# A change to a kernel

A Trainium2 kernel in raw Bass. Each change is traced through the code before it is run; then its result is given, and at the end why.

## The inputs

From the reference program:

~~~python
D_MODEL = 2048
BATCH = 1
SEQ = 256
DEPTH = 2
PLE_DIM = 256
D_A = D_MODEL // 2
A_GROUPS = 8
CONV_A_WIDTH = 31
D_B = D_MODEL // 2
RG_HEADS = 8
RG_HEAD_DIM = D_B // RG_HEADS
CONV_B_WIDTH = 4
RG_C = 8.0
SB_HEADS = 16
SB_HEAD_DIM = D_MODEL // SB_HEADS
BLOCK_Q = 128
D_FF = 4 * D_MODEL
N_EVEN = (DEPTH + 1) // 2
N_ODD = DEPTH // 2
EPS = 1e-6
D_IN_REC = 2 * D_A + 2 * D_B
kernel_name = "hybrid_conformer_rglru_stickbreaking_trunk"
_drawn_inputs = setup_inputs
def setup_inputs(seed: int = 0) -> dict:
    key = jax.random.key(seed)
    ks = jax.random.split(key, 32)
    f32 = jnp.float32
    nrm = lambda k, shape, fan_in: jax.random.normal(k, shape, f32) * (fan_in ** -0.5)
    gain = lambda k, shape: 1.0 + 0.05 * jax.random.normal(k, shape, f32)
    small = lambda k, shape: 0.02 * jax.random.normal(k, shape, f32)
    a_c = jax.random.uniform(ks[16], (N_EVEN, D_B), f32, 0.9, 0.999)
    a0 = a_c ** (1.0 / RG_C)
    rg_lambda = jnp.log(a0) - jnp.log1p(-a0)
    return {
        "x": jax.random.normal(ks[0], (BATCH, SEQ, D_MODEL), f32),
        "p": jax.random.normal(ks[1], (DEPTH, BATCH, SEQ, PLE_DIM), f32),
        "norm_mix_g": gain(ks[2], (DEPTH, D_MODEL)),
        "norm_mlp_g": gain(ks[3], (DEPTH, D_MODEL)),
        "norm_ple_g": gain(ks[4], (DEPTH, D_MODEL)),
        "norm_f_g": gain(ks[5], (D_MODEL,)),
        "w_in_rec": nrm(ks[6], (N_EVEN, D_MODEL, D_IN_REC), D_MODEL),
        "conv_a_w": nrm(ks[7], (N_EVEN, CONV_A_WIDTH, D_A), CONV_A_WIDTH),
        "conv_a_b": small(ks[8], (N_EVEN, D_A)),
        "ln_a_g": gain(ks[9], (N_EVEN, D_A)),
        "ln_a_b": small(ks[10], (N_EVEN, D_A)),
        "conv_b_w": nrm(ks[11], (N_EVEN, CONV_B_WIDTH, D_B), CONV_B_WIDTH),
        "conv_b_b": small(ks[12], (N_EVEN, D_B)),
        "w_rg_a": nrm(ks[13], (N_EVEN, RG_HEADS, RG_HEAD_DIM, RG_HEAD_DIM), RG_HEAD_DIM),
        "b_rg_a": small(ks[14], (N_EVEN, D_B)),
        "w_rg_x": nrm(ks[15], (N_EVEN, RG_HEADS, RG_HEAD_DIM, RG_HEAD_DIM), RG_HEAD_DIM),
        "b_rg_x": small(ks[17], (N_EVEN, D_B)),
        "rg_lambda": rg_lambda,
        "w_out_rec": nrm(ks[18], (N_EVEN, D_A + D_B, D_MODEL), D_A + D_B),
        "w_qkv": nrm(ks[19], (N_ODD, D_MODEL, 3 * D_MODEL), D_MODEL),
        "w_o_attn": nrm(ks[20], (N_ODD, D_MODEL, D_MODEL), D_MODEL),
        "w_mlp_up": nrm(ks[21], (DEPTH, D_MODEL, D_FF), D_MODEL),
        "w_mlp_down": nrm(ks[22], (DEPTH, D_FF, D_MODEL), D_FF),
        "w_ple_proj": nrm(ks[23], (DEPTH, PLE_DIM, D_MODEL), PLE_DIM),
        "w_ple_gate": nrm(ks[24], (DEPTH, D_MODEL, D_MODEL), D_MODEL),
    }
def setup_inputs(seed=0):
    import zlib
    import numpy as np
    out = dict(_drawn_inputs(seed))
    spreads = {}
    factors = {'norm_ple_g': 7.326, 'conv_a_b': 3.157, 'ln_a_b': 6.832, 'b_rg_a': 52.824, 'b_rg_x': 29.04}
    for name, (base, spread) in spreads.items():
        noise = np.random.default_rng([zlib.crc32(name.encode()), seed]).standard_normal(out[name].shape)
        drawn = base * np.exp(spread * noise) if base else spread * noise
        out[name] = __import__('jax').numpy.asarray(drawn.astype(out[name].dtype))
    for name, factor in factors.items():
        out[name] = (out[name] * factor).astype(out[name].dtype)
    return out
~~~

## The kernel

This version passes the check below. Parts that the changes do not touch are left out, as marked.

~~~python
from contextlib import ExitStack
import concourse.bass as bass
from concourse import mybir
P = 128
D = 2048
T = 256
DA = D // 2
DB = D // 2
CA = 31
CB = 4
DH = 128
NT = D // P
NG = D // T
NRAW = 4
NSPL = 8
# ... lines 16 to 24 left out
G_REC, C_REC = 0, 2
C_RG = 16
G_GLU, C_GLU = 8, 34
G_OUTB, C_OUTB = 16, 66
G_PLE0, C_PLE0 = 24, 82
# ... lines 30 to 40 left out
TAPS_PE = (18, 18, 18, 12)
def taps_upto(pair):
    return sum(TAPS_PE[:pair])
# ... lines 44 to 50 stand in the diff
def sums(m):
    return sum(1 for k in SUMMED if k < m and k % NSPL == m % NSPL)
GAIN = 0
# ... lines 54 to 63 left out
def trunk(nc, xT, pT, par, w_in, w_rg_a, w_rg_x, w_out, w_qkv, w_o, w_up, w_down, w_proj, w_gate, outT):
    with ExitStack() as ctx:
        def sb(name, shape, dt=F32):
            return ctx.enter_context(nc.sbuf_tensor(name, shape, dt))
        def sem(name):
            return ctx.enter_context(nc.semaphore(name))
# ... lines 70 to 72 left out
        cross = sb("cross", [P, 2, T])
        tv = sb("tv", [P, 2, T])
        nacc = sb("nacc", [P, T])
        rB = sb("rB", [P, T])
        rC = sb("rC", [P, 2])
        params = sb("params", [P, NPAR])
        lamc = sb("lamc", [P, 8])
        nlamc = sb("nlamc", [P, 8])
        small = sb("small", [P, 4, 8])
        onesD = sb("onesD", [P, P])
        onesA = sb("onesA", [P, P])
        epsb = sb("epsb", [P, 1])
# ... lines 85 to 88 left out
        with nc.sbuf_tensor("glu", [P, 8, PAD_A + T], F32) as glu, \
                nc.sbuf_tensor("xrp", [P, 2, XRP], F32) as xrp, \
                nc.sbuf_tensor("rest", [P, 8 * 2 * T - 8 * (PAD_A + T) - 2 * XRP], F32), \
                nc.sbuf_tensor("rg", [P, 8, 2, T], F32) as rg:
            pass
        XB = sb("XB", [P, NT, 2, T], F32R)
        with nc.sbuf_tensor("qk0", [P, 2, 2, 2, T], F32R) as qk0, nc.sbuf_tensor("v0", [P, 2, 2, T], F32R) as v0, \
                nc.sbuf_tensor("te", [P, 2, 384], F32) as te:
            pass
        pp = sb("pp", [P, NT, T])
        with nc.sbuf_tensor("wrg", [P, 2, 4, 2, 256], F32R) as wrg:
            pass
        with nc.sbuf_tensor("mlt", [P, 8, T], F32) as mlt, nc.sbuf_tensor("dec", [P, 8, T], F32) as dec:
            pass
        with nc.sbuf_tensor("y", [P, 8, T], F32) as y, nc.sbuf_tensor("y2", [P, T], F32) as y2, \
                nc.sbuf_tensor("dg", [P, NDG, P], F32) as dg, nc.sbuf_tensor("ident", [P, P], F32) as ident:
# ... lines 105 to 107 left out
        tl = sb("tl", [P, 2, 384])
        ws = sb("ws", [P, 2, 2, 384], F32R)
        qk, vv = (qk0, qk1), (v0, v1)
        ps = ctx.enter_context(nc.psum_tensor("ps", [P, 4, 512], F32))
        Z = ctx.enter_context(nc.psum_tensor("Z", [P, 2, 512], F32))
        O = ctx.enter_context(nc.psum_tensor("O", [P, 2, 512], F32))
# ... lines 114 to 122 left out
        half_done = sem("half_done")
        half_cross = sem("half_cross")
        half_step = sem("half_step")
        half_scaled = sem("half_scaled")
# ... lines 127 to 132 stand in the diff
        res_ready = sem("res_ready")
        sq_ready = sem("sq_ready")
        res_hi = sem("res_hi")
        sq_folded = sem("sq_folded")
        res_tiles = sem("res_tiles")
        nacc_clear = sem("nacc_clear")
        stat_ready = sem("stat_ready")
        root_ready = sem("root_ready")
        rstd_ready = sem("rstd_ready")
# ... lines 142 to 164 left out
        ln_stat = sem("ln_stat")
        ln_act = sem("ln_act")
        ln_vec = sem("ln_vec")
# ... lines 168 to 186 left out
        att_tiles = sem("att_tiles")
        out_scaled = sem("out_scaled")
        out_ready = sem("out_ready")
# ... lines 190 to 205 left out
        def bcast(ap, n):
            return ap.unsqueeze(1).broadcast_to([P, n, ap.shape[-1]])
# ... lines 208 to 213 left out
        def _(sp):
# ... lines 215 to 255 left out
            def load_x(k):
                t0, t1 = ((0, 2), (2, 4), (4, 8), (8, 12), (12, 16))[k]
# ... lines 258 to 306 left out
            for q, (t0, t1) in enumerate(OUT_PIECES):
                sp.wait_ge(out_ready, q + 1)
                sp.dma_start(outT[t0 * P:t1 * P, :].rearrange("(t p) n -> p t n", p=P),
                             h[:, t0:t1, :]).then_inc(stored, 16)
            sp.wait_ge(stored, 64)
        @block.gpsimd
        def _(pool):
            pool.memset(onesD[:, :], 1.0 / D)
            pool.memset(onesA[:, :], 1.0 / DA)
            pool.memset(epsb[:, :], EPS)
# ... lines 317 to 319 left out
            pool.memset(tl[:, 0, 0:P], -1.0)
            pool.memset(tl[:, 1, 0:P], 1.0).then_inc(consts_ready, 1)
            pool.wait_ge(consts_ready, 1)
            pool.affine_select(out=tl[:, 0, P:2 * P], in_=tl[:, 0, 0:P], compare_op=ALU.is_ge, fill=0.0, base=0,
                               pattern=[[-1, P]], channel_multiplier=1)
            pool.affine_select(out=ident[:, :], in_=y2[:, 0:P], compare_op=ALU.is_equal, fill=0.0, base=0,
                               pattern=[[-1, P]], channel_multiplier=1)
            pool.affine_select(out=mask[:, :], in_=tl[:, 1, 0:P], compare_op=ALU.is_gt, fill=0.0, base=0,
                               pattern=[[1, P]], channel_multiplier=-1).then_inc(consts_ready, 1)
            for n, m in enumerate(SUMMED):
# ... lines 330 to 335 stand in the diff
                c, w = slice(o * P, (o + 1) * P), spl[:, m % NSPL, :, :, :]
                if tokens_out:
                    pe.matmul(ps[:, b + o, :], x[:, kt, 0, c], w[:, q, :, :], start=start, stop=False)
                else:
                    pe.matmul(ps[:, b + o, :], w[:, q, 0, c], x[:, kt, :, :], start=start, stop=False)
            def lo_product(b, m, q, o, x, kt, stop, tokens_out):
                c, w = slice(o * P, (o + 1) * P), spl[:, m % NSPL, :, :, :]
                if tokens_out:
                    return pe.matmul(ps[:, b + o, 0:256], x[:, kt, 1, c], w[:, q, 0, :], start=False, stop=stop)
                return pe.matmul(ps[:, b + o, 0:256], w[:, q, 1, c], x[:, kt, 0, :], start=False, stop=stop)
            def chunk(b, m, it, x, kt0, first, last, tokens_out=False, releases=1):
                lo_there(pe, m, it)
                for q in range(4):
                    for o in range(2):
                        hi_product(b, m, q, o, x, kt0 + q, first and q == 0, tokens_out)
                    for o in range(2):
                        mm = lo_product(b, m, q, o, x, kt0 + q, last and q == 3, tokens_out)
                mm.then_inc(chunk_used, releases)
            def whole(g, gi, m, it, x, tiles=None):
# ... lines 355 to 364 left out
                for j in range(4):
                    lo_there(pe, m + j, it)
                    for q in range(4):
                        for o in range(2):
                            mm = lo_product(b, m + j, q, o, x, 4 * j + q, j == 3 and q == 3, False)
                    mm.then_inc(chunk_used, 1)
# ... lines 371 to 375 left out
            def small_gemm(g, m, x, tiles, rows, mid=None):
                pe.wait_ge(sum_ready, g - 1 if g == G_GLU else g - 2 if g - G_GLU < 3 else g - 3)
                for j, row in enumerate(rows):
# ... lines 379 to 383 left out
                    for q in range(4):
                        for o in range(2):
                            w = [spl[:, (m + j) % NSPL, q, k, o * P:(o + 1) * P] for k in range(2)]
                            mm = three(g, o, w, [x[:, row + q, k, :] for k in range(2)], j == 0 and q == 0 and o == 0,
# ... lines 388 to 413 left out
            def stats(n, columns=False):
                pe.wait_ge(sq_folded, 16 * (n + 1))
                if n > 0:
                    pe.wait_ge(rstd_ready, n)
                mm = pe.matmul(Z[:, 0, 0:256], onesD[:, :], nacc[:, :], start=True, stop=True)
                if columns:
                    for t in range(2):
                        mm = pe.matmul(Z[:, 0, 256 + t:257 + t], nacc[:, t * P:(t + 1) * P], onesD[:, 0:1],
                                       start=False, stop=True, skip_group_check=True)
                mm.then_inc(stat_ready, 1)
            def after_res(f):
                return [(res_tiles, f + 2 * j + 2) for j in range(4)]
            def ple(g, m, layer, units):
                for u in units:
# ... lines 428 to 430 left out
                    for k in range(2):
                        x = [spl[:, m % NSPL, 2 * layer + k, j, :] for j in range(2)]
                        for o in range(2):
                            w = [spl[:, c % NSPL, 2 * k + u % 2, j, o * P:(o + 1) * P] for j in range(2)]
                            mm = three(g + u, o, w, x, k == 0 and o == 0, k == 1)
# ... lines 436 to 439 left out
            def scores(pr, i, s):
# ... lines 441 to 444 left out
                for e in range(2):
                    for kt, cols, qs in ((0, slice(0, 256), slice(0, 256)), (1, slice(256, 384), slice(P, 256))):
                        kc = slice(kt * P, (kt + 1) * P)
                        for n, (kh, qh) in enumerate(((0, 0), (0, 1), (1, 0))):
                            mm = pe.matmul(Z[:, e, cols], k[:, e, kh, kc], q[:, e, qh, qs],
                                           start=(n == 0 and kt == 0), stop=False, skip_group_check=True)
                mm.then_inc(z_ready, 1)
            def suffix_sums(pr, i):
                pe.wait_ge(soft_split, i * 2 + (pr + 1))
                for e in range(2):
                    for hl in range(2):
                        pe.matmul(Z[:, e, 0:384], ngtri[:, :], ws[:, e, hl, 0:384],
                                  start=False, stop=False, skip_group_check=True)
                        mm = pe.matmul(Z[:, e, P:256], ngone[:, :], ws[:, e, hl, 256:384],
                                       start=False, stop=(hl == 1), skip_group_check=True)
                mm.then_inc(logw_ready, 1)
            def values(pr, i, s):
# ... lines 462 to 466 left out
                for e in range(2):
                    hc = slice(e * P, (e + 1) * P)
                    for kt, cols, wc in ((0, slice(0, 256), slice(0, 256)), (1, slice(P, 256), slice(256, 384))):
                        for n, (vh, wh) in enumerate(((0, 0), (0, 1), (1, 0))):
                            mm = pe.matmul(O[:, e, cols], v[:, kt, vh, hc], ws[:, e, wh, wc],
                                           start=(n == 0 and kt == 0), stop=(n == 2 and kt == 1),
                                           skip_group_check=True)
                mm.then_inc(o_ready, 1)
# ... lines 475 to 500 left out
            def by_halves(g, m, x):
                b = 2 * (g % 2)
                pe.wait_ge(sum_ready, g - 1)
                for o in range(2):
                    c = slice(o * P, (o + 1) * P)
# ... lines 506 to 518 stand in the diff
                    for s in range(2):
                        whole(g + s, i * 2, m + 4 * s, i, x)
                if halves:
# ... lines 522 to 524 left out
            first_pair(G_REC, 0, XA, after_res(0))
            def rg_head(pair, j):
# ... lines 527 to 530 left out
                B, x = (Z, O)[pair % 2][:, j, :], XB[:, 8 + 2 * pair + j, :, :]
                for a in range(2):
                    w = wrg[:, a, pair, :, j * P:(j + 1) * P]
                    for n, (wh, xh) in enumerate(((0, 0), (0, 1), (1, 0))):
                        mm = pe.matmul(B[:, a * T:(a + 1) * T], w[:, wh, :], x[:, xh, :], start=(a == 0 and n == 0),
                                       stop=(a == 1 and n == 2), skip_group_check=True)
                mm.then_inc(rg_done, 1)
# ... lines 538 to 552 left out
            def conv(pair, part, parts):
                if part == 0 and pair == 0:
                    pe.wait_ge(rg_act, 6)
                if part == 0:
                    pe.wait_ge(glu_ready, pair + 1)
                if part == 0 and pair >= 2:
                    pe.wait_ge(conv_taken, pair - 1)
                n = TAPS_PE[pair]
                for k in range(part * n // parts, (part + 1) * n // parts):
                    tap = taps_upto(pair) + k
                    pe.wait_ge(dg_ready, tap + 1)
                    pe.matmul(O[:, pair % 2, 0:256], dg[:, tap % NDG, :], glu[:, bass.ds(pair * 2 + 1, 1), k:k + T],
                              start=(k == 0), stop=(k == n - 1), skip_group_check=True).then_inc(dg_used, 1)
# ... lines 566 to 568 left out
            for c in range(1, 4):
                small_gemm(G_GLU + 2 * c, C_GLU + 8 * c, XA, None, rows, None if c == 1 else lambda: conv(c - 2, 2, 3))
                small_gemm(G_GLU + 2 * c + 1, C_GLU + 8 * c + 4, XA, None, rows, lambda: conv(c - 1, 0, 3))
                conv(c - 1, 1, 3)
# ... lines 573 to 580 stand in the diff
            ple(G_PLE0, C_PLE0, 0, range(8))
            for s in range(NG):
                small_gemm(G_OUTA + s, C_OUTA + 2 * s, XB, [(ya_tiles, 1), (ya_tiles, 2)], (0, 4))
            mlp(G_MLP0, C_MLP0, XA, XB, 8, 1, 0)
            after_norm(G_GATE0, C_GATE0, XA, 16, 2)
            def pair(s, i, first):
                g, m = G_QKV + 3 * s, C_QKV + 12 * s
                if first:
                    first_pair(g, m, XB, after_res(24), lambda: stats(3, columns=True))
# ... lines 590 to 600 left out
            ple(G_PLE1, C_PLE1, 1, range(8))
            suffix_sums(7, 0)
# ... lines 603 to 609 stand in the diff
                return act.activation(out, in_, ACT.Copy, scale=scale)
            def split(m, it=0):
                if m < CHUNKS:
                    act.wait_ge(raw_landed[m % NRAW], it * (16 * 8 // NRAW) + 16 * (m // NRAW + 1))
                    if counts(m - NSPL + 1, it):
                        act.wait_ge(chunk_used, it * 8 + (m - NSPL + 1))
                    copy(spl[:, m % NSPL, :, 0, :], raw[:, m % NRAW, :, :]).then_inc(hi_ready, 1)
                    if m in SUMMED:
                        copy(spl[:, m % NSPL, :, 1, :], raw[:, m % NRAW, :, :], -1.0).then_inc(neg_ready, 1)
            def period(m, it, k=4):
                for q in range(k):
                    split(m + NSPL + q, it)
            def split_rg(j):
                m = C_RG + j
                act.wait_ge(raw_landed[m % NRAW], 16 * (m // NRAW + 1))
                copy(wrg[:, j, :, 0, :], raw[:, m % NRAW, :, :]).then_inc(hi_ready, 1)
            def take_cross(g, gi, ready):
                if counts(g, gi):
                    act.wait_ge(sum_ready, gi + g)
                act.wait_ge(*ready)
                b = 2 * (g % 2)
                copy(cross[:, :, :], ps[:, b:b + 2, 256:512]).then_inc(cross_copied, 1)
            def group_done(m, it):
                return chunk_used, it * 8 + (m + 4)
# ... lines 634 to 644 left out
            def norm(n, columns=False):
                act.wait_ge(stat_ready, n + 1)
                r = act.activation(rB[:, :], Z[:, 0, 0:256], ACT.Sqrt, bias=epsb[:, :])
                if columns:
                    r = act.activation(rC[:, :], Z[:, 0, 256:258], ACT.Sqrt, bias=epsb[:, :])
                r.then_inc(root_ready, 1)
# ... lines 651 to 725 left out
                for s in range(2 if X is not None else 1):
                    gate(g + 6 + s, 0, m + 24 + 4 * s, 0, k + 6 + s, hidx + 6 + s, 12 + 2 * s, n, X)
# ... lines 728 to 741 stand in the diff
            act.dma_start(params[:, 0:CONV_A_W], par[:, 0:CONV_A_W]).then_inc(par_landed, 16)
            act.dma_start(params[:, CONV_A_W:], par[:, CONV_A_W:]).then_inc(par_rest, 16)
            act.wait_ge(consts_ready, 2)
            act.activation(small[:, 3, 0:1], epsb[:, :], ACT.Identity)
            act.wait_ge(par_landed, 16)
            def square_x(k):
                act.activation(pp[:, 4 * k:4 * k + 4, :], h[:, 4 * k:4 * k + 4, :], ACT.Square).then_inc(sq_ready, 2)
# ... lines 749 to 761 left out
            def round_x(c):
                act.wait_ge(xr_step, c * 9 + 9)
                copy(XB[:, bass.ds(c * 2 + 8, 2), 0, :], pp[:, bass.ds(c * 2, 2), :]).then_inc(xr_hi, 1)
            def gelu_gate(c):
                act.wait_ge(gr_scaled, c + 1)
                act.activation(pp[:, bass.ds(c * 2 + 8, 2), :], tv[:, :, :], ACT.Gelu_apprx_tanh).then_inc(gr_ready, 1)
            def head_sigmoids(pair):
                act.wait_ge(rg_done, pair * 2 + 2)
                for j in range(2):
                    for a, bias in enumerate((RG_BA, RG_BX)):
                        r = act.activation(rg[:, 2 * pair + j, a, :], (Z, O)[pair % 2][:, j, a * T:(a + 1) * T],
                                           ACT.Sigmoid, bias=par_col(2 * pair + bias + j))
                r.then_inc(rg_act, 1)
# ... lines 775 to 792 stand in the diff
                gelu_gate(c)
            def rg_exp(half):
                act.wait_ge(lam_chain, LAM_STEPS)
                act.wait_ge(rg_act, (2, 6)[half])
                for t in range(4 * half, 4 * half + 4):
                    r = act.activation(dec[:, t, :], rg[:, t, 0, :], ACT.Exp, scale=nlamc[:, t:t + 1])
                r.then_inc(rg_act, 1)
            def rg_tanh(half):
                for t in range(4 * half, 4 * half + 4):
                    r = act.activation(mlt[:, t, :], rg[:, t, 0, :], ACT.Tanh, scale=lamc[:, t:t + 1])
                r.then_inc(rg_act, 1)
            def glu_gate(c):
                act.wait_ge(sum_ready, G_GLU + 2 * c + 2)
                act.activation(tv[:, :, :], tv[:, :, :], ACT.Sigmoid).then_inc(glu_sig, 1)
            for m in range(8, 11):
                split(m)
            take_cross(G_REC, 0, (chunk_used, 7))
# ... lines 810 to 837 left out
            act.activation(mlt[:, :, :], mlt[:, :, :], ACT.Sqrt).then_inc(rg_act, 1)
# ... lines 839 to 853 left out
            def glu_pair(c):
                for q in range(8):
                    tap_matrices(c - 1, q, 8)
                    split(C_GLU + NSPL + 8 * c + q)
                    if c == 1 and q == 4:
                        act.wait_ge(rg_vec, 9)
                        copy(XB[:, 8:16, 0, :], pp[:, 0:8, :]).then_inc(rg_act, 1)
# ... lines 861 to 865 left out
            def ple_out(g, m, layer, units):
                for u in units:
                    if u == 0:
                        act.wait_ge(sum_ready, g)
                    act.wait_ge(*((ple_done, 7 * layer + u + 1) if u < 7 else (chunk_used, m + 5)))
                    copy(pp[:, 2 * u:2 * u + 2, :], ps[:, (g + u) % 4, :]).then_inc(sum_ready, 1)
# ... lines 872 to 893 stand in the diff
                residual((sum_ready, G_OUTA + s + 1), None, 2 * s, 1, XA)
            mlp(G_MLP0, C_MLP0, 0, H_MLP0, 1, XB, 2, XA)
            gates(G_GATE0, C_GATE0, 0, H_GATE0, 2, 3, XB)
            def soft_abs(pr, i):
                act.wait_ge(z_ready, i * 2 + (pr + 1))
                act.activation(te[:, :, :], Z[:, :, 0:384], ACT.Abs).then_inc(z_abs, 1)
            def soft_exp(pr, i):
# ... lines 901 to 903 left out
                act.activation(te[:, :, :], te[:, :, :], ACT.Ln, bias=1.0).then_inc(z_log, 1)
            def soft_round(pr, i):
                act.wait_ge(soft_ready, i * 2 + (pr + 1))
                copy(ws[:, :, 0, :], tl[:, :, :]).then_inc(soft_hi, 1)
            def weights_exp(pr, i):
                act.wait_ge(logw_cut, i * 2 + (pr + 1))
                act.activation(tl[:, :, :], tl[:, :, :], ACT.Exp).then_inc(w_exp, 1)
            def weights_round(pr, i):
                act.wait_ge(w_ready, i * 2 + (pr + 1))
                copy(ws[:, :, 0, :], tl[:, :, :]).then_inc(w_hi, 1)
            def out_round(pr, i):
                act.wait_ge(o_ready, i * 2 + (pr + 1))
                copy(XA[:, bass.ds(i * 4 + 2 * pr, 2), 0, :], O[:, :, 0:256]).then_inc(o_hi, 1)
            def qkv(part, s, i, first=False):
# ... lines 918 to 935 left out
                copy(out, tv[:, :, :]).then_inc(qk_hi, 1)
# ... lines 937 to 944 left out
            ple_out(G_PLE1, C_PLE1, 1, (0,))
            soft_exp(7, 0)
            ple_out(G_PLE1, C_PLE1, 1, (1, 2))
            soft_round(7, 0)
            ple_out(G_PLE1, C_PLE1, 1, range(3, 8))
            weights_exp(7, 0)
            period(C_PLE1, 0, 2)
            weights_round(7, 0)
            period(C_PLE1 + 2, 0, 3)
            out_groups(G_OUT1, C_OUT1, H_OUT1, 4, XB, {
                4: lambda: out_round(7, 0)})
# ... lines 956 to 962 stand in the diff
                if m < CHUNKS and m not in SUMMED:
                    dve.wait_ge(hi_ready, it * 8 + (m + 1))
                    s = spl[:, m % NSPL, :, :, :]
                    dve.tensor_tensor(s[:, :, 1, :], raw[:, m % NRAW, :, :], s[:, :, 0, :].bitcast(F32),
                                      ALU.subtract).then_inc(lo_ready, 1)
# ... lines 968 to 973 left out
            def period(m, it, k=4):
                for q in range(k):
                    split(m + NSPL + q, it)
# ... lines 977 to 989 left out
            def take_sum(g, gi, out=None):
                b = 2 * (g % 2)
                dve.wait_ge(cross_copied, gi + (crossed(g) + 1))
                dve.tensor_tensor(tv[:, :, :] if out is None else out, cross[:, :, :], ps[:, b:b + 2, 0:256],
                                  ALU.add).then_inc(sum_ready, 1)
            def scaled(g, gi, out, done):
                dve.wait_ge(sum_ready, gi + (g + 1))
                dve.tensor_tensor(out, tv[:, :, :], bcast(rB[:, :], 2), ALU.mult).then_inc(done, 1)
            def norm(n, columns=False):
                dve.wait_ge(root_ready, n + 1)
                r = dve.reciprocal(rB[:, :], rB[:, :])
                if columns:
                    r = dve.reciprocal(rC[:, :], rC[:, :])
                r.then_inc(rstd_ready, 1)
                dve.wait_ge(rstd_ready, n + 1)
# ... lines 1005 to 1093 left out
            def gates(g, m, k, f, hidx, norm_in, n, X):
# ... lines 1095 to 1098 left out
                        gate(g + s, i * 2, m + 4 * s, i, i * 2 + (k + s), i * 2 + (f + s), i * 2 + (hidx + s),
                             i * 4 + 2 * s, n, X)
                for s in range(2 if X is not None else 1):
# ... lines 1102 to 1119 stand in the diff
            def link(ins):
                steps[0] += 1
# ... lines 1122 to 1125 left out
            dve.tensor_copy(ngtri[:, :], tl[:, 0, P:2 * P])
            dve.tensor_copy(ngone[:, :], tl[:, 0, 0:P])
# ... lines 1128 to 1133 left out
            def fold_x(k):
                dve.wait_ge(sq_ready, 2 * k + 2)
                if k > 1:
                    dve.wait_ge(sq_folded, k - 1)
                dve.tensor_tensor(pp[:, 0:4, :], pp[:, 0:4, :], pp[:, 4 * k:4 * k + 4, :], ALU.add).then_inc(sq_folded, 1)
# ... lines 1139 to 1146 left out
            dve.wait_ge(sq_folded, 3)
            dve.tensor_tensor(pp[:, 0:2, :], pp[:, 0:2, :], pp[:, 2:4, :], ALU.add).then_inc(sq_folded, 1)
            split(11)
            dve.wait_ge(sq_folded, 4)
            dve.tensor_tensor(nacc[:, :], pp[:, 0, :], pp[:, 1, :], ALU.add).then_inc(sq_folded, 12)
            def short_conv(c):
                for n in range(2 * CB):
# ... lines 1154 to 1158 left out
                    if k == 0:
                        r = dve.tensor_scalar(o, x, w, par_col(t + CONV_B_B), ALU.mult, ALU.add)
                    else:
                        r = dve.scalar_tensor_tensor(out=o, in0=x, scalar=w, in1=o, op0=ALU.mult, op1=ALU.add)
                    r.then_inc(xr_step, 1)
            def x_value(c):
                take_sum(G_REC, c * 2)
                scaled(G_REC, c * 2, xrp[:, :, PAD_B:PAD_B + T], xr_step)
# ... lines 1167 to 1169 left out
                lo_of(XB, c * 2 + 8, 2, pp[:, bass.ds(c * 2, 2), :]).then_inc(xr_tiles, 1)
            def gate_value(c):
# ... lines 1172 to 1194 stand in the diff
            split(13)
            take_sum(G_REC + 1, 0)
            split(14)
            split(15)
            norm(0)
            dve.tensor_tensor(xr, xr, bcast(rB[:, :], 2), ALU.mult).then_inc(xr_step, 1)
            short_conv(0)
            dve.wait_ge(sum_ready, 2)
            dve.tensor_tensor(tv[:, :, :], tv[:, :, :], bcast(rB[:, :], 2), ALU.mult).then_inc(gr_scaled, 1)
# ... lines 1204 to 1207 left out
            take_sum(G_REC + 2, 0, xr)
            split(19)
            dve.wait_ge(sum_ready, 3)
            dve.tensor_tensor(xr, xr, bcast(rB[:, :], 2), ALU.mult).then_inc(xr_step, 1)
# ... lines 1212 to 1238 left out
            def rg_input(half):
                dve.wait_ge(rg_act, (2, 6)[half])
                t = slice(4 * half, 4 * half + 4)
                dve.tensor_tensor(i_[:, t, :], i_[:, t, :], pp[:, t, :], ALU.mult).then_inc(rg_vec, 1)
            def rg_decay(half):
                dve.wait_ge(rg_act, (4, 8)[half])
                t = slice(4 * half, 4 * half + 4)
                dve.tensor_tensor(r_[:, t, :], dec[:, t, :], dec[:, t, :], ALU.mult).then_inc(rg_vec, 1)
# ... lines 1247 to 1286 left out
            def conv(pair, q):
                first, y2t, second = y[:, bass.ds(pair * 2, 1), :], y2[:, :].unsqueeze(1), y[:, bass.ds(pair * 2 + 1, 1), :]
                base, on_pe = steps_upto(pair), TAPS_PE[pair]
                def seconds(n):
                    return n * (CA - on_pe) // (CA + 1)
                def step(n):
                    return n + seconds(n)
                if q == 0:
                    dve.wait_ge(glu_ready, pair + 1)
                for n in range(4 * q, 4 * q + 4):
                    o = (first, y2t)[n % 2]
                    if n < CA:
                        x, w = glu[:, bass.ds(pair * 2, 1), n:n + T], par_col(pair * (2 * CA) + (CONV_A_W + n))
                    if n >= 2:
                        dve.wait_ge(conv_step, base + step(n - 2 if n < CA else n - 1) + 1)
                    if n == 0:
                        r = dve.tensor_scalar(o, x, w, par_col(pair * 2 + CONV_A_B), ALU.mult, ALU.add)
                    elif n == 1:
                        r = dve.tensor_scalar(o, x, w, None, ALU.mult)
                    elif n < CA:
                        r = dve.scalar_tensor_tensor(out=o, in0=x, scalar=w, in1=o, op0=ALU.mult, op1=ALU.add)
                    else:
                        r = dve.tensor_tensor(first, first, y2t, ALU.add)
                    r.then_inc(conv_step, 1)
                    if seconds(n + 1) > seconds(n):
                        j = seconds(n)
                        x = glu[:, bass.ds(pair * 2 + 1, 1), on_pe + j:on_pe + j + T]
                        w = par_col(pair * (2 * CA) + (CONV_A_W + CA + on_pe + j))
                        if j == 0:
                            r = dve.tensor_scalar(second, x, w, par_col(pair * 2 + (1 + CONV_A_B)), ALU.mult, ALU.add)
                        else:
                            n0 = max(k for k in range(n) if seconds(k + 1) > seconds(k))
                            dve.wait_ge(conv_step, base + n0 + 1 + j)
                            r = dve.scalar_tensor_tensor(out=second, in0=x, scalar=w, in1=second,
                                                         op0=ALU.mult, op1=ALU.add)
                        r.then_inc(conv_step, 1)
                if q == 7:
                    dve.wait_ge(conv_step, steps_upto(pair + 1))
            def conv_end(pair):
                dve.wait_ge(dg_used, taps_upto(pair + 1))
                second = y[:, bass.ds(pair * 2 + 1, 1), :]
                dve.tensor_tensor(second, second, O[:, pair % 2, 0:256].unsqueeze(1), ALU.add).then_inc(conv_taken, 1)
# ... lines 1329 to 1337 left out
            def glu_pair(c):
                for q in range(8):
# ... lines 1340 to 1345 left out
                    if c == 1 and q == 2:
                        dve.wait_ge(rg_vec, 8)
                        dve.tensor_tensor(pp[:, 0:8, :], r_, pp[:, 8:16, :], ALU.mult).then_inc(rg_vec, 1)
# ... lines 1349 to 1354 left out
            def add_small(g, m, t0):
                dve.wait_ge(chunk_used, m + 2)
                ht = h[:, bass.ds(t0, 2), :]
                dve.tensor_tensor(ht, ht, ps[:, g % 4, :].rearrange("p (o n) -> p o n", o=2), ALU.add).then_inc(sum_ready, 1)
            def tree(out):
                dve.tensor_tensor(dec[:, 0:4, :], dec[:, 0:4, :], dec[:, 4:8, :], ALU.add).then_inc(ln_sum, 1)
                dve.wait_ge(ln_sum, 7)
                dve.tensor_tensor(dec[:, 0:2, :], dec[:, 0:2, :], dec[:, 2:4, :], ALU.add).then_inc(ln_sum, 1)
                dve.wait_ge(ln_sum, 8)
                dve.tensor_tensor(out, dec[:, 0, :], dec[:, 1, :], ALU.add).then_inc(ln_part, 1)
            for s in range(NG):
                for q in range(2):
# ... lines 1367 to 1389 stand in the diff
            period(C_PLE0, 0, 5)
            dve.wait_ge(ln_vec, 4)
# ... lines 1392 to 1400 left out
            z = Z[:, :, 0:384]
            def keep_earlier_keys(done):
                d = tl[:, :, :].rearrange("p e (b n) -> p e b n", n=P)[:, :, 0:3:2, :]
                dve.tensor_tensor(d, d, mask[:, :].unsqueeze(1).unsqueeze(1).broadcast_to([P, 2, 2, P]),
                                  ALU.mult).then_inc(done, 1)
            def soft_sum(pr, i):
                dve.wait_ge(z_log, i * 2 + (pr + 1))
                dve.scalar_tensor_tensor(out=tl[:, :, :], in0=z, scalar=0.0, in1=te[:, :, :],
                                         op0=ALU.max, op1=ALU.add).then_inc(soft_raw, 1)
# ... lines 1410 to 1415 left out
            def weights_cut(pr, i):
                dve.wait_ge(logw_ready, i * 2 + (pr + 1))
                dve.tensor_scalar(tl[:, :, :], z, 0.0, None, ALU.min).then_inc(logw_cut, 1)
# ... lines 1419 to 1425 left out
            def out_rest(pr, i):
                dve.wait_ge(o_hi, i * 2 + (pr + 1))
                lo_of(XA, i * 4 + 2 * pr, 2, O[:, :, 0:256]).then_inc(att_tiles, 1)
            def qkv(part, s, i, first=False):
# ... lines 1430 to 1445 left out
                if part == 0:
                    dve.scalar_tensor_tensor(out=tv[:, :, :], in0=tv[:, :, :], scalar=float(DH) ** -0.5,
                                             in1=bcast(rB[:, :], 2), op0=ALU.mult, op1=ALU.mult).then_inc(qk_scaled, 1)
                elif part == 1:
                    dve.tensor_tensor(tv[:, :, :], tv[:, :, :], bcast(rB[:, :], 2), ALU.mult).then_inc(qk_scaled, 1)
# ... lines 1451 to 1456 left out
                lo_of(X, 0, 2, tv[:, :, :]).then_inc(qk_split, 1)
# ... lines 1458 to 1469 left out
            period(C_PLE1, 0, 2)
            weights_rest(7, 0)
            period(C_PLE1 + 2, 0, 3)
            out_groups(G_OUT1, C_OUT1, H_OUT1, 32, 4, XB, {
                4: lambda: out_rest(7, 0)})
# ... lines 1475 to 1485 stand in the diff
def kernel(x, p, norm_mix_g, norm_mlp_g, norm_ple_g, norm_f_g, w_in_rec, conv_a_w, conv_a_b, ln_a_g, ln_a_b,
           conv_b_w, conv_b_b, w_rg_a, b_rg_a, w_rg_x, b_rg_x, rg_lambda, w_out_rec, w_qkv, w_o_attn,
# ... lines 1488 to 1509 left out
~~~

## The check

Each version is built for the chip and then run in the instruction-level simulator with its race detector on. The run must end, and the outputs must be finite and agree with the reference within bounds. A version can fail by a data race, a semaphore race, a deadlock, NaN or inf, wrong values, a read of memory that it has not written, or a refusal by the build. The simulator fills memory that was never written with NaN and refuses most reads of bytes that still belong to an earlier tile. The race detector takes semaphore waits and drains, with what follows from them, as order. Queue order serves between TensorE's matmuls and transposes, except in the row-tile case below; on another engine it does not order a compute instruction's write after an earlier compute instruction's read, whatever the distance. It also counts as data races, when nothing orders them, two engines on one PSUM bank and 32-partition quadrant, reads included; two matmuls from different row tiles of one tiling mode into one bank and quadrant; and two Pool instructions in which different Q7 cores both read or both write the same 16 partitions, the cores being counted from each operand's start partition. A wait on an engine's compute instruction covers its earlier compute instructions. Most reads of SBUF or PSUM bytes last written under another tensor's name are refused, padding included.

## Change 1, to the kernel above

~~~diff
--- before.py
+++ after.py
@@ -44,7 +44,7 @@
 def steps_upto(pair):
     return sum(2 * CA + 1 - n for n in TAPS_PE[:pair])
 LAM_STEPS = 17
-OUT_PIECES = ((0, 5), (5, 10), (10, 14), (14, 16))
+OUT_PIECES = ((0, 2), (2, 6), (6, 11), (11, 16))
 SUMMED = tuple(range(C_GLU + 17, C_PLE0, 2))
 def cuts(m):
     return m - sum(1 for k in SUMMED if k < m)
@@ -127,6 +127,8 @@
         half_sig = sem("half_sig")
         half_h = sem("half_h")
         half_sq = sem("half_sq")
+        ident_ready = sem("ident_ready")
+        rstd_spread = sem("rstd_spread")
         consts_ready = sem("consts_ready")
         cross_copied = sem("cross_copied")
         sum_ready = sem("sum_ready")
@@ -330,6 +332,11 @@
                 pool.wait_ge(neg_ready, n + 1)
                 pool.dma_start(spl[:, m % NSPL, :, 1, :].bitcast(F32), raw[:, m % NRAW, :, :],
                                accum_op=ALU.add).then_inc(lo_summed[m % NSPL], 16)
+            pool.wait_ge(att_tiles, 8)
+            pool.memset(tl[:, 0, 0:P], 1.0).then_inc(ident_ready, 1)
+            pool.wait_ge(ident_ready, 1)
+            pool.affine_select(out=tl[:, 1, 0:P], in_=tl[:, 0, 0:P], compare_op=ALU.is_equal, fill=0.0, base=0,
+                               pattern=[[-1, P]], channel_multiplier=1).then_inc(ident_ready, 1)
         @block.tensor
         def _(pe):
             def hi_product(b, m, q, o, x, kt, start, tokens_out):
@@ -506,13 +513,36 @@
                     for j in range(4):
                         lo_there(pe, m + j, 0)
                         w = spl[:, (m + j) % NSPL, :, :, c]
-                        for q in range(4):
-                            pe.matmul(ps[:, b + o, :], w[:, q, 0, :], x[:, 4 * j + q, :, :],
-                                      start=(j == 0 and q == 0), stop=False)
-                        for q in range(4):
-                            mm = pe.matmul(ps[:, b + o, 0:256], w[:, q, 1, :], x[:, 4 * j + q, 0, :],
-                                           start=False, stop=(j == 3 and q == 3))
+                        if o == 0:
+                            for q in range(4):
+                                pe.matmul(ps[:, b, :], w[:, q, 0, :], x[:, 4 * j + q, :, :],
+                                          start=(j == 0 and q == 0), stop=False)
+                            for q in range(4):
+                                mm = pe.matmul(ps[:, b, 0:256], w[:, q, 1, :], x[:, 4 * j + q, 0, :],
+                                               start=False, stop=(j == 3 and q == 3))
+                        else:
+                            for q in range(4):
+                                for n, (wh, xh) in enumerate(((0, 0), (0, 1), (1, 0))):
+                                    mm = pe.matmul(ps[:, b + 1, 0:256], w[:, q, wh, :], x[:, 4 * j + q, xh, :],
+                                                   start=(j == 0 and q == 0 and n == 0),
+                                                   stop=(j == 3 and q == 3 and n == 2))
                     mm.then_inc(half_done, 1)
+            def last_stats():
+                pe.wait_ge(sq_folded, 127)
+                for t in range(2):
+                    pe.matmul(Z[:, 0, t:t + 1], nacc[:, t * P:(t + 1) * P], onesD[:, 0:1],
+                              start=(t == 0), stop=False, skip_group_check=True)
+                pe.wait_ge(half_sq, 2)
+                for t in range(2):
+                    mm = pe.matmul(Z[:, 0, t:t + 1], tv[:, 1, t * P:(t + 1) * P], onesD[:, 0:1],
+                                   start=False, stop=(t == 1), skip_group_check=True)
+                mm.then_inc(stat_ready, 1)
+                pe.wait_ge(ident_ready, 2)
+                pe.wait_ge(rstd_ready, 7)
+                for t in range(2):
+                    mm = pe.matmul(O[:, 0, t * P:(t + 1) * P], rC[:, t:t + 1].broadcast_to([P, P]), tl[:, 1, 0:P],
+                                   start=(t == 0), stop=True, skip_group_check=True)
+                mm.then_inc(rstd_spread, 1)
             def after_norm(g, m, x, f_in, norm, halves=False):
                 first_pair(g, m, x, after_res(f_in), lambda: stats(norm))
                 with pe.Fori(1, 3 if halves else 4) as i:
@@ -573,8 +603,10 @@
             def ln_mean(n):
                 pe.wait_ge(ln_part, n)
                 pe.matmul(Z[:, 0, 0:256], onesA[:, :], nacc[:, :], start=True, stop=True).then_inc(ln_stat, 1)
-            mids = {0: lambda: conv(2, 2, 3), 5: lambda: ln_mean(1), 7: lambda: ln_mean(2)}
+            mids = {0: lambda: conv(2, 2, 3), 4: lambda: ln_mean(1)}
             for s in range(NG):
+                if s == 6:
+                    ln_mean(2)
                 small_gemm(G_OUTB + s, C_OUTB + 2 * s, XB, [(yb_tiles, 1), (yb_tiles, 1)], (8, 12), mids.get(s))
                 if s < 4:
                     conv(3, s, 4)
@@ -603,7 +635,7 @@
             square(G_OUT1, C_OUT1, XA, [(att_tiles, 2 * j + 2) for j in range(4)], lambda: values(7, 0, 1))
             mlp(G_MLP1, C_MLP1, XB, XA, 32, 4, 32)
             after_norm(G_GATE1, C_GATE1, XB, 40, 5, halves=True)
-            stats(6)
+            last_stats()
         @block.scalar
         def _(act):
             def copy(out, in_, scale=1.0):
@@ -728,14 +760,18 @@
             def last_gate(g, n):
                 act.wait_ge(sum_ready, g)
                 for o in range(2):
-                    act.wait_ge(half_done, o + 1)
-                    copy(cross[:, o, :], ps[:, 2 * (g % 2) + o, 256:512]).then_inc(half_cross, 1)
+                    if o == 0:
+                        act.wait_ge(half_done, 1)
+                        copy(cross[:, 0, :], ps[:, 2 * (g % 2), 256:512]).then_inc(half_cross, 1)
                     act.wait_ge(half_scaled, o + 1)
                     act.activation(tv[:, o, :], tv[:, o, :], ACT.Sigmoid).then_inc(half_sig, 1)
                     if o == 1:
-                        act.activation(rC[:, 0:1], epsb[:, :], ACT.Sqrt)
+                        act.activation(lamc[:, 0:1], epsb[:, :], ACT.Sqrt)
+                        act.wait_ge(stat_ready, 7)
+                        act.activation(rC[:, :], Z[:, 0, 0:2], ACT.Sqrt, bias=epsb[:, :]).then_inc(root_ready, 1)
                     act.wait_ge(half_h, o + 1)
-                    act.activation(tv[:, o, :], h[:, 14 + o, :], ACT.Square).then_inc(half_sq, 1)
+                    if o == 0:
+                        act.activation(tv[:, 0, :], h[:, 14, :], ACT.Square).then_inc(half_sq, 1)
                     act.wait_ge(half_sq, o + 1)
                     act.activation(h[:, 14 + o, :], h[:, 14 + o, :], ACT.Identity,
                                    scale=gain(n, 14 + o)).then_inc(out_scaled, 1)
@@ -775,18 +811,26 @@
             def rec_pair(c):
                 m = C_REC + NSPL + 8 * c
                 if c == 3:
+                    split(m)
                     head_sigmoids(1)
                     rg_exp(0)
-                    split(m)
+                    take_cross(G_REC + 2 * c, 0, group_done(C_REC + 8 * c, 0))
+                    split(m + 1)
                     rg_tanh(0)
-                    split(m + 1)
-                for q in range(0 if c < 3 else 2, 4):
-                    split(m + q)
-                take_cross(G_REC + 2 * c, 0, group_done(C_REC + 8 * c, 0))
-                for q in range(4, 6):
-                    split(m + q)
-                head_sigmoids((0, 2)[c - 2])
-                round_x(c)
+                    for q in range(2, 4):
+                        split(m + q)
+                    round_x(c)
+                    for q in range(4, 6):
+                        split(m + q)
+                    head_sigmoids(2)
+                else:
+                    for q in range(4):
+                        split(m + q)
+                    take_cross(G_REC + 2 * c, 0, group_done(C_REC + 8 * c, 0))
+                    for q in range(4, 6):
+                        split(m + q)
+                    head_sigmoids(0)
+                    round_x(c)
                 for q in range(6, 8):
                     split(m + q)
                 take_cross(G_REC + 2 * c + 1, 0, group_done(C_REC + 8 * c + 4, 0))
@@ -872,22 +916,28 @@
             for s in range(NG):
                 if s < 4:
                     tap_matrices(3, s, 4)
-                period(C_OUTB + 2 * s, 0, 2)
+                for q in range(2):
+                    split(C_OUTB + 2 * s + q + NSPL)
+                    if s == 4 and q == 0:
+                        act.wait_ge(ln_vec, 1)
+                        act.activation(dec[:, :, :], y[:, :, :], ACT.Square).then_inc(ln_act, 1)
                 if s == 5:
-                    act.wait_ge(ln_vec, 1)
-                    act.activation(dec[:, :, :], y[:, :, :], ACT.Square).then_inc(ln_act, 1)
-            act.wait_ge(ln_stat, 2)
-            act.activation(nacc[:, :], Z[:, 0, 0:256], ACT.Sqrt, bias=epsb[:, :]).then_inc(ln_act, 1)
-            ple_out(G_PLE0, C_PLE0, 0, (0, 1))
-            for k in range(2):
+                    act.wait_ge(ln_stat, 2)
+                    act.activation(nacc[:, :], Z[:, 0, 0:256], ACT.Sqrt, bias=epsb[:, :]).then_inc(ln_act, 1)
+            def ln_silu(k):
                 act.wait_ge(ln_vec, 3 + k)
                 for t in range(4 * k, 4 * k + 4):
                     r = act.activation(y[:, t, :], y[:, t, :], ACT.Silu, scale=par_col(LN_G + t), bias=par_col(LN_B + t))
                 r.then_inc(ln_act, 1)
-                ple_out(G_PLE0, C_PLE0, 0, ((2, 3), (6,))[k])
+            def ln_round(k):
                 act.wait_ge(ln_act, 3 + 2 * k)
                 copy(XB[:, 4 * k:4 * k + 4, 0, :], y[:, 4 * k:4 * k + 4, :]).then_inc(ln_act, 1)
-                ple_out(G_PLE0, C_PLE0, 0, ((4, 5), (7,))[k])
+            ln_silu(0)
+            ln_round(0)
+            ple_out(G_PLE0, C_PLE0, 0, (0, 1))
+            ln_silu(1)
+            ln_round(1)
+            ple_out(G_PLE0, C_PLE0, 0, range(2, 8))
             period(C_PLE0, 0, 5)
             for s in range(NG):
                 period(C_OUTA + 2 * s, 0, 2)
@@ -956,7 +1006,6 @@
             mlp(G_MLP1, C_MLP1, 32, H_MLP1, 4, XA, 5, XB)
             gates(G_GATE1, C_GATE1, 8, H_GATE1, 5, 6, None)
             last_gate(G_GATE1 + 7, 6)
-            norm(6)
         @block.vector
         def _(dve):
             def split(m, it=0):
@@ -1102,18 +1151,25 @@
                     gate(g + 6 + s, 0, m + 24 + 4 * s, 0, k + 6 + s, f + 6 + s, hidx + 6 + s, 12 + 2 * s, n, X)
             def last_gate(g, f):
                 for o in range(2):
-                    v, t = tv[:, o, :], 14 + o
-                    dve.wait_ge(half_cross, o + 1)
-                    dve.tensor_tensor(v, cross[:, o, :], ps[:, 2 * (g % 2) + o, 0:256], ALU.add).then_inc(half_step, 1)
-                    dve.wait_ge(half_step, 2 * o + 1)
-                    dve.tensor_tensor(v, v, rB[:, :], ALU.mult).then_inc(half_scaled, 1)
+                    v, t, b = tv[:, o, :], 14 + o, 2 * (g % 2) + o
+                    if o == 0:
+                        dve.wait_ge(half_cross, 1)
+                        dve.tensor_tensor(v, cross[:, 0, :], ps[:, b, 0:256], ALU.add).then_inc(half_step, 1)
+                        dve.wait_ge(half_step, 1)
+                        dve.tensor_tensor(v, v, rB[:, :], ALU.mult).then_inc(half_scaled, 1)
+                    else:
+                        dve.wait_ge(half_done, 2)
+                        dve.tensor_tensor(v, ps[:, b, 0:256], rB[:, :], ALU.mult).then_inc(half_scaled, 1)
                     dve.wait_ge(half_sig, o + 1)
                     dve.tensor_tensor(v, v, pp[:, t, :], ALU.mult).then_inc(half_step, 1)
-                    dve.wait_ge(half_step, 2 * o + 2)
+                    dve.wait_ge(half_step, 2 + o)
                     dve.tensor_tensor(h[:, t, :], h[:, t, :], v, ALU.add).then_inc(half_h, 1)
-                    dve.wait_ge(half_sq, o + 1)
-                    dve.tensor_tensor(nacc[:, :], nacc[:, :], v, ALU.add).then_inc(sq_folded, 1)
-                    dve.wait_ge(sq_folded, 2 * f + o + 1)
+                    if o == 0:
+                        dve.wait_ge(half_sq, 1)
+                        dve.tensor_tensor(nacc[:, :], nacc[:, :], v, ALU.add).then_inc(sq_folded, 1)
+                    else:
+                        dve.wait_ge(half_h, 2)
+                        dve.tensor_tensor(v, h[:, t, :], h[:, t, :], ALU.mult).then_inc(half_sq, 1)
             lam = params[:, LAMBDA:LAMBDA + 8]
             poly, e_, s2, s1 = (small[:, j, :] for j in range(4))
             steps = [0]
@@ -1172,23 +1228,26 @@
                 take_sum(G_REC + 1, c * 2)
                 scaled(G_REC + 1, c * 2, tv[:, :, :], gr_scaled)
             def rec_pair(c, decays=False):
-                split(C_REC + NSPL, c)
-                split(C_REC + NSPL + 1, c)
-                if decays:
-                    rg_input(0)
-                split(C_REC + NSPL + 2, c)
-                split(C_REC + NSPL + 3, c)
+                m = C_REC + NSPL + 8 * c
+                split(m)
+                if not decays:
+                    for q in range(1, 4):
+                        split(m + q)
                 dve.wait_ge(gr_ready, c)
                 x_value(c)
                 if decays:
-                    rg_decay(0)
-                for q in range(4, 6):
-                    split(C_REC + NSPL + q, c)
+                    rg_input(0)
+                    for q in range(1, 4):
+                        split(m + q)
+                else:
+                    for q in range(4, 6):
+                        split(m + q)
                 x_rest(c)
                 if decays:
+                    rg_decay(0)
                     rg_root(0)
-                for q in range(6, 8):
-                    split(C_REC + NSPL + q, c)
+                for q in range(4 if decays else 6, 8):
+                    split(m + q)
                 gate_value(c)
             dve.wait_ge(par_rest, 16)
             split(12)
@@ -1367,23 +1426,23 @@
                     if s < 4:
                         conv(3, 2 * s + q)
                     split(C_OUTB + 2 * s + q + NSPL)
-                    if s == 4 and q == 1:
+                    if s == 4 and q == 0:
                         dve.wait_ge(ln_stat, 1)
                         dve.tensor_tensor(y[:, :, :], y[:, :, :], bcast(Z[:, 0, 0:256], 8), ALU.subtract).then_inc(ln_vec, 1)
-                    if s == 6 and q == 0:
                         dve.wait_ge(ln_act, 1)
                         tree(nacc[:, :])
+                    if s == 6 and q == 0:
+                        dve.wait_ge(ln_act, 2)
+                        dve.reciprocal(nacc[:, :], nacc[:, :]).then_inc(ln_vec, 1)
+                        dve.wait_ge(ln_vec, 2)
+                        for k in range(2):
+                            yk = y[:, 4 * k:4 * k + 4, :]
+                            dve.tensor_tensor(yk, yk, bcast(nacc[:, :], 4), ALU.mult).then_inc(ln_vec, 1)
                 add_small(G_OUTB + s, C_OUTB + 2 * s, 2 * s)
                 if s == 1:
                     conv_end(2)
                 if s == 3:
                     conv_end(3)
-            dve.wait_ge(ln_act, 2)
-            dve.reciprocal(nacc[:, :], nacc[:, :]).then_inc(ln_vec, 1)
-            dve.wait_ge(ln_vec, 2)
-            for k in range(2):
-                yk = y[:, 4 * k:4 * k + 4, :]
-                dve.tensor_tensor(yk, yk, bcast(nacc[:, :], 4), ALU.mult).then_inc(ln_vec, 1)
             for k in range(2):
                 dve.wait_ge(ln_act, 4 + 2 * k)
                 lo_of(XB, 4 * k, 4, y[:, 4 * k:4 * k + 4, :]).then_inc(ya_tiles, 1)
@@ -1475,11 +1534,13 @@
             mlp(G_MLP1, C_MLP1, 32, H_MLP1, 4, XA, 40, 5, XB)
             gates(G_GATE1, C_GATE1, 8, 48, H_GATE1, 5, 6, None)
             last_gate(G_GATE1 + 7, 55)
-            norm(6)
-            dve.wait_ge(out_scaled, 9)
-            for t0, t1 in OUT_PIECES:
+            dve.wait_ge(root_ready, 7)
+            dve.reciprocal(rC[:, :], rC[:, :]).then_inc(rstd_ready, 1)
+            dve.wait_ge(rstd_spread, 1)
+            for q, (t0, t1) in enumerate(OUT_PIECES):
+                dve.wait_ge(out_scaled, (1, 3, 6, 9)[q])
                 hq = h[:, t0:t1, :]
-                dve.tensor_tensor(hq, hq, bcast(rB[:, :], t1 - t0), ALU.mult).then_inc(out_ready, 1)
+                dve.tensor_tensor(hq, hq, bcast(O[:, 0, 0:256], t1 - t0), ALU.mult).then_inc(out_ready, 1)
 def _columns(a, n):
     import numpy as np
     return np.asarray(a).reshape(-1, n, P).transpose(2, 0, 1).reshape(P, -1)
~~~

### Trace

1. Hunks in diff order.
 - `OUT_PIECES` is recut: 2, 4, 5 and 5 tiles of `h`.
 - Semaphores `ident_ready` and `rstd_spread` are added.
 - Pool, after `att_tiles` 8, writes an identity into `tl[:, 1, 0:P]`.
 - PE `by_halves`: output half 1 uses three 256-wide products into `ps[:, b + 1, 0:256]`.
 - PE `last_stats()` replaces `stats(6)`: column sums in Z bank 0, then a spread into O bank 0.
 - PE `mids`: `ln_mean(1)` moves to s=4, `ln_mean(2)` to before s=6.
 - ACT `last_gate`: one cross copy, one Square, the root of `rC` moved in.
 - ACT `rec_pair`, ACT layer-norm order, and removal of ACT `norm(6)`.
 - DVE `last_gate`, `rec_pair`, layer-norm order, and the final scaling from O.

2. `OUT_PIECES` and the output. SP waits `out_ready` q+1 and stores `h[:, t0:t1, :]`; the pieces cover 0 to 16 and there are still four, so `stored` reaches 64. DVE waits `out_scaled` (1, 3, 6, 9). The old code waited for 9 in all, and the last two come from `last_gate` (tiles 14 and 15), leaving seven for tiles 0 to 13, two tiles each. Value 1 gives tiles 0-1, 3 gives 0-5, 6 gives 0-11 and 9 gives all. Each piece is covered.

3. Pool identity. `tl` is last used by the attention weights; `att_tiles` 8 comes from DVE `out_rest`, which follows `o_hi` and hence the value products fed from `ws`, themselves rounded from `tl`. The memset increments `ident_ready` to 1, Pool waits for 1, and `affine_select` keeps the diagonal and brings it to 2. PE waits 2. Both operands cover the same partitions, so no Q7 core crosses into another's. Closed.

4. `by_halves`. For o=1 the terms are hi·hi, hi·lo and lo·hi, all into columns 0:256, with start at j=0,q=0,n=0 and stop at j=3,q=3,n=2. No cross half remains, so DVE reads `ps[:, b, 0:256]` directly after `half_done` 2. `half_cross` reaches only 1, and DVE waits only for 1. `half_step`: o=0 gives 1 and 2; o=1 gives 3, and the wait is 2+1=3. These counts agree.

5. `last_stats`, first wait: `pe.wait_ge(sq_folded, 127)`. What does `sq_folded` reach? The start is printed: `fold_x` increments by 1, the code then waits for 3, adds 1 (4), then adds 12, giving 16. That matches `stats(0)`, which waits 16·1. Each norm from 1 to 5 adds 16, two for each of eight groups, because `stats(n)` waits 16·(n+1).
 The group numbers agree: `out_groups` passes 32 for norm 4, `mlp` 40 for norm 5, `gates` 48 for norm 6, and `last_gate` 55. Before `last_gate` the count is 2·55 = 110.

6. The old `last_gate` incremented once per half and waited `2 * f + o + 1`, so 111 and 112; 112 is exactly the 16·7 on which `stats(6)` waited. In the new one the increment stands only under `if o == 0`, so the count becomes 111. For o=1, DVE squares into `v` and increments `half_sq` instead. The final value is thus 111, and the wait asks for 127.

7. Could unseen lines raise the count by 16? Suppose the earlier total were 126 before `last_gate`. Then the old `stats(6)`, waiting for 112, would have read `nacc` while DVE was still adding into it, and its result would miss parts of the sum. The passing version excludes that. The diff adds no other `sq_folded` increment. 111 stands, and PE stops at this wait.

8. What hangs with it? ACT in `last_gate`, o=1, now has `act.wait_ge(stat_ready, 7)`, and `stat_ready` reaches 7 only by `mm.then_inc(stat_ready, 1)` after the PE wait. ACT therefore never gets to its last `out_scaled`. DVE waits `root_ready` 7 from ACT, and SP waits `out_ready` 1. No engine in that chain can supply the missing 16.

9. Apart from the count, would the chain have been sound? PE waits `half_sq` 2, whose two increments are ACT's Square for o=0 and DVE's square for o=1; `nacc` follows `half_sq` 1. The second pair of Z products accumulates onto columns 0 and 1 of the same bank, started once at t=0. ACT's warm-up Sqrt now writes `lamc`, not `rC`. The defect is the threshold alone.

10. Layer norm, in case something fails sooner. DVE at s=4, q=0 waits `ln_stat` 1, issued by PE inside s=4. It subtracts, then waits `ln_act` 1, which ACT issues at s=4 after its own split and `ln_vec` 1. `tree` writes `nacc` after `ln_stat` 1, so after the first read. PE's `ln_mean(2)` before s=6 waits `ln_part` 2, given by `tree`, and its Z write follows the subtract. ACT takes `ln_stat` 2 at the end of s=5, needing earlier PE groups and `ln_part` 2 from `tree` at s=4; the chunks of s=5 were split several rounds before. DVE's reciprocal at s=6 waits `ln_act` 2. No cycle appears.

11. `ln_silu`/`ln_round`: `ln_vec` 3 and 4 follow the reciprocal's 2. `ln_act` becomes 3, 4, 5, 6; the rounds wait 3 and 5 and DVE waits 4 and 6. Consistent.

12. `rec_pair`, c=3. ACT's order of `rg_act` increments stays sigmoid 2, exp 3, tanh 4, sigmoid 5. DVE `rg_input(0)` waits 2 and `rg_decay(0)` waits 4. `take_cross` now precedes chunk m+1, and DVE's `x_value` follows split(m). ACT's `round_x` waits `xr_step`, produced by `x_value` before DVE waits for any later split. The new `split(m)` indices equal the old base plus 8·c, so slots match. The call lines are left out.

13. Weighing. The earlier reorderings show no unordered access in the printed lines. The wait for 127 against a final count of 111 is met on every schedule, near the end of the run, leaving PE, ACT, DVE and SP waiting for ever. The forecast is a hang.

Verdict before the run: it deadlocks (chance of passing: 3 in 100).

### Result

The version deadlocked.

~~~text
DeadlockException: Deadlock detected!
simulate(): machine quiescent with 23 timeline(s) still parked — deadlock:
  The program has branches, so an instruction said to be still to come may never run.
  Core 0: PE is stuck at I-9022 (Matmult, kernel.py:533): sq_folded (Sem138) is 111 and must be >= 127. Everything found on this core that adds to it has run; DVE I-15622 (TensorTensor, kernel.py:1169) is the last in program order.
  Core 0: PL is stuck at I-15656 (EventSemaphore, just after kernel.py:338): barrier_Pool_Activation_PE_DVE_SP_gather (Sem96) is 0 and must be >= 4. SP I-15653 (Drain, just after kernel.py:311) would add 1, but comes 5 instructions after I-1539, where SP is stuck; 3 more instructions would add to it.
  Core 0: SP is stuck at I-1539 (DMACopy, kernel.py:311): out_ready (Sem191) is 0 and must be >= 1. DVE I-15635 (TensorTe
~~~

## Trying a fix

Steps 5 to 8 found this fault: PE, at `pe.wait_ge(sq_folded, 127)`, holds at 111 of 127, DVE I-15622 being the last adder. SP's `out_ready` 0 of 1 and Pool's barrier follow. The message is cut in SP's line. The wait must ask for 111, the half-0 fold.

~~~diff
--- before.py
+++ after.py
@@ -529,5 +529,5 @@
                     mm.then_inc(half_done, 1)
             def last_stats():
-                pe.wait_ge(sq_folded, 127)
+                pe.wait_ge(sq_folded, 111)
                 for t in range(2):
                     pe.matmul(Z[:, 0, t:t + 1], nacc[:, t * P:(t + 1) * P], onesD[:, 0:1],
~~~

The count of 111 is DVE's last add into `nacc`, so PE reads the finished sum; tile 15's square comes in through `half_sq` 2. Then `stat_ready` 7, `root_ready` 7, `rstd_ready` 7 and `rstd_spread` 1 follow in turn. The tail after the wait has not run before: the accumulation in Z, the spread into O and the split `out_scaled` counts could hide a second fault, though the printed waits order them. Chance of passing: 88 in 100.

The patched version passed the check.

The pass confirms that the threshold was the fault and that the tail behind it, the Z accumulation, the spread into O and the four output pieces, holds in the simulator; the patched version was not run on a chip. The patch cures the fault and gives up no part of the change: PE still waits for the last add into `nacc`. The layer-norm and `rec_pair` hunks passed only together with the rest.

## Why change 1 failed

The deciding rule is from the code: a wait for a count above the sum of every increment is never met. Before the change each half added one to `sq_folded`, and `stats(6)` asked for exactly the total that the two halves completed. A chip would hang too, since the Trainium skill's page on debugging hangs names unsatisfiable semaphore waits as a cause; not run there.

The trace in hindsight. The forecast of a hang was right, and step 6 decided it. Step 5 took sixteen per norm from call arguments and partly left-out loops, and step 7 excluded a higher total by the old threshold; the printed count settles both. Step 8's chain agrees with the message for PE and SP, while the ACT and DVE lines are not in the printed part of it. Step 12 rested on left-out call lines and on the unprinted part of `x_value`; the patched version, which differs from the failing one only in the threshold, settles that those reorderings pass the check. The conclusions of steps 9 to 11, that nothing else in those lines fails, are borne out the same way.

To carry over. When a change adds, removes or moves an increment of a running semaphore, or rewrites a threshold on it, recount the total of all its increments and compare it with every later threshold, above all one newly written as a literal.
